# A change to a kernel

A Trainium2 kernel in Tile. Each change is traced through the code before it is run; then its result is given, and at the end why.

## The inputs

From the reference program:

~~~python
D_MODEL = 1024
BATCH = 1
SEQ = 1024
DEPTH = 2
N_MIXERS = 2
RWKV_HEAD = 64
RWKV_HEADS = D_MODEL // RWKV_HEAD
DECAY_LORA = 64
AAA_LORA = 64
MV_LORA = 32
GATE_LORA = 160
GN_EPS = 64e-5
N_RWKV_BRANCHES = 6
ATT_HEADS = 16
QK_HEAD = 64
V_HEAD = 64
Q_LORA = 256
KV_LORA = 128
IDX_HEADS = 8
IDX_DIM = 64
TOPK_MAX = 256
Q_BLOCK = 128
DSA_IN = Q_LORA + KV_LORA + IDX_DIM + IDX_HEADS
REL_BUCKETS = 32
REL_MAX_DIST = 128
D_FF = 2816
CONV_W = 3
DN_ALPHA = (2 * DEPTH) ** 0.25
DN_BETA = (8 * DEPTH) ** -0.25
LN_EPS = 1e-5
kernel_name = "hybrid_rwkv7_dsa_convffn_deepnorm"
~~~

The reference program's inputs, by name, type and shape:

~~~text
x: float32 [1, 1024, 1024]
ln_g: float32 [2, 2, 1024]
ln_b: float32 [2, 2, 1024]
rwkv_mix: float32 [1, 6, 1024]
rwkv_w_rkv: float32 [1, 3, 1024, 1024]
rwkv_w0: float32 [1, 1024]
rwkv_w1: float32 [1, 1024, 64]
rwkv_w2: float32 [1, 64, 1024]
rwkv_a0: float32 [1, 1024]
rwkv_a1: float32 [1, 1024, 64]
rwkv_a2: float32 [1, 64, 1024]
rwkv_v0: float32 [0, 1024]
rwkv_v1: float32 [0, 1024, 32]
rwkv_v2: float32 [0, 32, 1024]
rwkv_g1: float32 [1, 1024, 160]
rwkv_g2: float32 [1, 160, 1024]
rwkv_k_k: float32 [1, 1024]
rwkv_k_a: float32 [1, 1024]
rwkv_r_k: float32 [1, 16, 64]
rwkv_lnx_g: float32 [1, 1024]
rwkv_lnx_b: float32 [1, 1024]
rwkv_w_o: float32 [1, 1024, 1024]
dsa_w_in: float32 [1, 1024, 456]
dsa_q_norm_g: float32 [1, 256]
dsa_kv_norm_g: float32 [1, 128]
dsa_w_uq: float32 [1, 256, 1024]
dsa_w_uk: float32 [1, 16, 64, 128]
dsa_w_uv: float32 [1, 16, 128, 64]
dsa_w_qidx: float32 [1, 256, 512]
dsa_kidx_g: float32 [1, 64]
dsa_kidx_b: float32 [1, 64]
dsa_w_o: float32 [1, 1024, 1024]
rel_bias: float32 [32, 16]
ffn_w_up: float32 [2, 1024, 5632]
ffn_conv_w: float32 [2, 3, 5632]
ffn_conv_b: float32 [2, 5632]
ffn_w_down: float32 [2, 2816, 1024]
~~~

## The kernel

This version passes the check below. Parts that the changes do not touch are left out, as marked.

~~~python
import math
from contextlib import ExitStack, nullcontext
import concourse.bass as bass
import concourse.tile as tile
from concourse import mybir
F32 = mybir.dt.float32
F32R = mybir.dt.float32r
BF16 = mybir.dt.bfloat16
AF = mybir.ActivationFunctionType
ALU = mybir.AluOpType
AX = mybir.AxisListType
D = 1024
T = 1024
KT = 8
E05 = math.exp(-0.5)
ALPHA = 4.0 ** 0.25
LN_EPS = 1e-5
GN_EPS = 64e-5
F_FF = 2816
NF = F_FF // 128
V_MIX, V_W0, V_A0, V_KK, V_KA, V_RK = 0, 48, 56, 64, 72, 80
V_CW, V_CB = 88, 88 + 2 * 3 * 44
V_END = V_CB + 2 * 44
B_LG, B_LB, B_LN = 0, 1, 2
class Ctx:
    pass
class Rows:
    def __init__(self, pool, name):
        self.tiles = [pool.tile([128, D], F32, name=f"{name}_{i}") for i in range(8)]
    def __getitem__(self, idx):
        r, c = idx if isinstance(idx, tuple) else (idx, slice(None))
        return self.tiles[r.start // 128][:, c]
def f32(ap):
    return ap.bitcast(F32)
def split(k, raw, hi, lo, hi_eng="a", lo_eng="p"):
    nc = k.nc
    if hi_eng == "a":
        nc.scalar.copy(hi, raw)
    elif hi_eng == "v":
        nc.vector.tensor_copy(hi, raw)
    else:
        nc.gpsimd.tensor_scalar(hi, raw, 1.0, 0.0, ALU.mult, ALU.add)
    eng = nc.vector if lo_eng == "v" else nc.gpsimd
    eng.tensor_tensor(lo, raw, f32(hi), ALU.subtract)
def mm3(k, ps, lhs, rhs, start, stop, **kw):
    mm = k.nc.tensor.matmul
    mm(ps, lhs[0], rhs[0], start=start, stop=False, **kw)
    mm(ps, lhs[0], rhs[1], start=False, stop=False, **kw)
    mm(ps, lhs[1], rhs[0], start=False, stop=stop, **kw)
def rstd_of(k, pool, var, n, eps, scale=1.0, tag="rs"):
    nc = k.nc
    ve = pool.tile([128, n], F32, name="ve", tag=tag + "v", bufs=2)
    nc.vector.tensor_scalar(ve, var, scale, eps, ALU.mult, ALU.add)
    rs = pool.tile([128, n], F32, name="rs", tag=tag + "r", bufs=2)
    nc.gpsimd.tensor_tensor(rs, ve, k.mhalf[:, :n], ALU.pow)
    return rs
def layer_norm_rows(k, pool, res, g, b, out, eng="pp", sums=None, junk=None):
    nc = k.nc
    def tiny(name, n=1):
        return pool.tile([128, n], F32, name=name, tag=name, bufs=2)
    ve, rs, nm = tiny("lnve"), tiny("lnrs"), tiny("lnnm")
    if sums is None:
        st, mv = tiny("lnst", 12), tiny("lnmv", 2)
# ... lines 64 to 84 left out
def load_rows(k, pool, idx, tag, bufs):
    t = pool.tile([128, D], F32, name=f"row{idx}", tag=tag, bufs=bufs)
    k.nc.sync.dma_start(t, k.bvec[idx : idx + 1, :].to_broadcast([128, D]))
    return t
def wsplit(k, u, ap, n=512, lo_eng="v", raw=None):
    raw = (raw or u)("wr")[:, :n]
    lo, hi = u("wl", F32R)[:, :n], u("wh", F32R)[:, :n]
    k.nc.sync.dma_start(raw, ap)
    split(k, raw, hi, lo, "a", lo_eng)
    return hi, lo
def out_z(k, acc, Z, z, g):
    zt = [z(tt, g) for tt in range(4)]
    for i in range(4):
        pt = acc("zt")
        for tt in range(4):
            k.nc.tensor.transpose(pt[:, tt * 128 : (tt + 1) * 128], zt[tt][:, i * 128 : (i + 1) * 128], k.ident)
        split(k, pt, Z[:, 0, i], Z[:, 1, i], "a", "v")
    return Z
def residual(k, r, src, row, ch, ps):
    k.nc.sync.dma_start(r, src[row : row + 128, ch * 512 : (ch + 1) * 512])
    k.nc.vector.scalar_tensor_tensor(r, r, ALPHA, ps, ALU.mult, ALU.add)
def norm_store(k, pool, r, lnw, dst, row, eng="pp", **kw):
    layer_norm_rows(k, pool, r, *lnw, r, eng, **kw)
    for ch in range(2):
        k.nc.sync.dma_start(dst[row : row + 128, ch * 512 : (ch + 1) * 512], r[ch])
# ... lines 110 to 130 left out
    def w_of(kt, ch, u, lo_eng):
        return wsplit(k, u, w_ap[kt * 128 : (kt + 1) * 128, ch * 512 : (ch + 1) * 512], lo_eng=lo_eng, raw=raw)
    def part(tt, ch, kt, w):
        Zk = Z[kt // 4][:, :, kt % 4, tt * 128 : tt * 128 + 128]
        mm3(k, a[tt, ch], (Zk[:, 0], Zk[:, 1]), w, kt == 0, kt == KT - 1)
# ... lines 136 to 163 left out
def run(gen, n=1 << 30):
    for _ in range(n):
        if next(gen, gen) is gen:
            return
def interleave(main, n, *sides):
    done = [0] * len(sides)
    for i, _ in enumerate(main):
        for j, (side, m) in enumerate(sides):
            want = min(m, -(-m * (i + 1) // n))
            run(side, want - done[j])
            done[j] = want
    for side, m in sides:
        run(side)
def chain(*gens):
    for g in gens:
        yield from g
def once(f, *args):
    f(*args)
    yield
class Pools:
    def __init__(self, tc):
        self.tc, self.open = tc, {}
    def add(self, name, **kw):
        cm = self.tc.tile_pool(name=name, bufs=1, reuse_waits="tile", **kw)
        pool = cm.__enter__()
        self.open[id(pool)] = cm
        return pool
    def psum(self, name, **kw):
        return self.add(name, space=bass.MemoryType.PSUM, **kw)
    def close(self, *pools):
        for p in pools:
            self.open.pop(id(p)).__exit__(None, None, None)
CFG = {'order': 'k0 r0 a0 A0 v0 x1 l0 l1 x0 d0 b0 i0 w0 W0 r1 d1', 'da': 'p', 'db': 'p', 'kk': 'p', 'uv': 'a', 'go': 'v', 'gz': 'p', 'wr': 'pppv', 'wk': 'vp', 'wv': 'pv', 'xl': 'ppp', 'xp': 'vppppppp', 'p1': 'q0 w q5 i4 t1 at i5', 'n1': 27, 'n2a': 26, 'n2b': 19, 'n3': 20, 'n4': 12, 'qp': 2, 'lag': 2, 'cm': 'pppp', 'phc': 'aaaa', 'olc': 'a', 'qm': 'av', 'quq': 'p', 'quk': 'v', 'sh': 16, 'tc': 'a', 'kve': 'a', 'cB': 'a', 'cU': 'a', 'cY': 'a', 'cV': 'aaaa', 'cR': 'aaaa', 'cT': 'a', 'cM': 'a', 'cUV': 'v', 'sq': 'a', 'kkE': 'a', 'pfl': 'n', 'l2': 'v', 'l1': 'v', 'wo0': 'vppvppvp', 'wl': 'ppvv', 'wl2': 'v', 'wl3': 'vv', 'gz2': 'v', 'yq': 'a', 'pfo': 0, 'pf0': 0, 'pf1': 1, 'pf2': 2, 'dwo0': 'pppppppp', 'dwl': 'vvvv', 'dwl2': 'v', 'dwl3': 'vv', 'tke': 'av', 'rt': 'f2 l0 z f0 f1 p0 p2 l1 f3 p1 p3 p4 l2 l4 l5 l3', 'dt': 'l0 a z l1 p0 p4 p2 p3 p1 l5 l2 l3 l4', 'eT1': 'pvpvvvpv', 'eT3': 'pvpvpppv', 'fs0': 'x0 x1 y1 y0 x2 y2 x3 y3 r0 r1 u0 r3 u3 r2 u4 u6 u2 u7 u5 u1', 'fs1': 'x0 y0 x1 x3 y1 x2 y2 r0 u0 y3 r1 r2 u1 r3 u3 u4 u2 u5 u6 u7', 'eT2': 'vvvvvvvv', 'e22': 'vvvvvvvv', 'eR': 'vvvvvvvv', 'tkp': 'vv', 'kvs': 1, 'ln0': 'pp', 'ln1': 'vv', 'ln2': 'pppppppv', 'ln3': 'pppppppv', 'ln4': ['pp', 'pp'], 'gl': 2, 'ga': '0g1g', 'dl0': 'pppppvppp'}
CP = lambda k, n: k.nc.vector.tensor_copy if n == "v" else k.nc.scalar.copy
def rwkv(k, src, dst):
    nc, tc = k.nc, k.tc
    E = lambda n: nc.vector if CFG[n] == "v" else nc.gpsimd
    pools = Pools(tc)
    P_, M_ = pools.add("rw", side="left"), pools.add("rwm", side="left")
    PS = pools.psum("rwps")
    DR = k.dram
    zs = Rows(DR, "zs")
    gsc = DR.tile([2, 160, 512], F32, name="gsc")
    def u(name, dt=F32):
        return P_.tile([128, 512], dt, name=name, tag="u", bufs=k.NU)
    def t(name, dt=F32):
        return M_.tile([128, 512], dt, name=name, tag="t", bufs=5)
    def w4(name, shape):
        return P_.tile(shape, F32, name=name, tag="w", bufs=1)
    def acc(name):
        return PS.tile([128, 512], F32, name=name, tag="acc", bufs=4)
    def mi(name):
        return PS.tile([128, 512], F32, name=name, tag="mi", bufs=1)
    def ud(name):
        return PS.tile([128, 512], F32, name=name, tag="ud", bufs=1)
    def stp(name):
        return PS.tile([128, 512], F32, name=name, tag="st", bufs=2)
    maskA = M_.tile([128, 128], F32, name="maskA")
    nc.sync.dma_start(maskA, k.c_maskA)
    selB = M_.tile([40, 4, 128], F32R, name="selB")
# ... lines 224 to 226 left out
    bsel = M_.tile([128, 2], F32, name="bsel")
    nc.sync.dma_start(bsel, k.c_bsel)
    smask = M_.tile([128, 512], F32, name="smask")
    nc.vector.memset(smask, 1.0)
    nc.vector.memset(smask.rearrange("p (c i) -> p c i", i=64)[:, :, 0:1], 0.0)
    omka = M_.tile([128, 8], F32, name="omka")
    nc.vector.tensor_scalar(omka, k.vec[:, V_KA : V_KA + 8], -1.0, 1.0, ALU.mult, ALU.add)
    omm = M_.tile([128, 48], F32, name="omm")
    nc.vector.tensor_scalar(omm, k.vec[:, V_MIX : V_MIX + 48], -1.0, 1.0, ALU.mult, ALU.add)
    SB = [M_.tile([128, 4, 2, 64], F32, name=f"S{g}") for g in range(2)]
    for z in SB:
        nc.gpsimd.memset(z, 0.0)
    halo = M_.tile([128, 8], F32, name="halo")
    nc.gpsimd.memset(halo, 0.0)
    st = {}
    un = {}
    def load_x(hf):
        xT = P_.tile([128, 8, 513], F32, name="xT", tag="xT", bufs=1)
# ... lines 245 to 261 left out
        st[hf] = dict(xT=xT)
    def mixed(hf, kt, n, xx=None, eng="p"):
        xT = st[hf]["xT"]
        xm, lo, hi = t("xm"), u("xml", F32R), u("xmh", F32R)
        c = V_MIX + 8 * n + kt
        mix = k.vec[:, c : c + 1]
        if xx is not None:
            nc.vector.scalar_tensor_tensor(xm, xx, mix, xT[:, kt, 1:513], ALU.mult, ALU.add)
        else:
            nc.scalar.activation(xm, xT[:, kt, 1:513], AF.Copy, scale=omm[:, c - V_MIX : c - V_MIX + 1])
            nc.vector.scalar_tensor_tensor(xm, xT[:, kt, 0:512], mix, xm, ALU.mult, ALU.add)
        split(k, xm, hi, lo, "a", eng)
        return hi, lo
    def wtile(ap, n=512, lo_eng="v"):
        return wsplit(k, u, ap, n, lo_eng, raw)
    def raw(name):
        return P_.tile([128, 512], F32, name=name, tag="raw", bufs=3)
    def lora1(hf):
# ... lines 280 to 290 left out
        hw = M_.tile([128, 512], F32R, name="hw", tag="hw", bufs=1)
# ... lines 292 to 295 left out
        ha = M_.tile([128, 512], F32R, name="ha", tag="ha", bufs=1)
# ... lines 297 to 305 left out
        st[hf].update(hw=hw, ha=ha)
    ahead = {}
    PF = [CFG['pf0'], CFG['pf1'], CFG['pf2']]
    def operands(hf, n, g, kt):
        w = wtile(
            k.w_rkv[n, kt * 128 : (kt + 1) * 128, g * 512 : (g + 1) * 512],
            lo_eng=(p_ := CFG[("wr", "wk", "wv")[n]])[kt % len(p_)],
        )
        return w, mixed(hf, kt, n, None, CFG["xp"][kt])
    def prefetch(hf, n, g, m):
        for kt in range(m):
            ahead[hf, n, g, kt] = operands(hf, n, g, kt)
    def proj(hf, n, g, token_major):
        a = [acc("pa") for _ in range(4)]
        for kt in range(KT):
            w, xm = ahead.pop((hf, n, g, kt), None) or operands(hf, n, g, kt)
            f, e = kt == 0, kt == KT - 1
            for m in range(4):
                sl = slice(m * 128, (m + 1) * 128)
                if token_major:
                    mm3(k, a[m], (xm[0][:, sl], xm[1][:, sl]), w, f, e)
                else:
                    mm3(k, a[m], (w[0][:, sl], w[1][:, sl]), xm, f, e)
        return a
    def vproj(hf, g):
        a = proj(hf, 2, g, True)
        if g == 0 and CFG["pfl"] == "n":
            prefetch(hf, 0, 1, PF[0])
        v = un[hf, g]["v"] = []
        for tt in range(4):
            v.append(M_.tile([128, 512], F32, name="v", tag="v", bufs=4))
            CP(k, CFG["cV"][tt])(v[tt], a[tt])
    def slot(ap, x):
        return ap.rearrange("p (c x i) -> p c x i", x=2, i=64)[:, :, x, :]
    def v2(ap):
        return ap.rearrange("p (c i) -> p c i", i=64)
    def lora2(hf, g):
        h_ = st[hf]
        AR = P_.tile([128, 4, 1024], F32, name="AR", tag="AR", bufs=2)
# ... lines 345 to 360 left out
    def decays(hf, g):
        s = un[hf, g]
        AR, sg = s["AR"], s["sg"]
        BK = P_.tile([128, 4, 1024], F32, name="BK", tag="BK", bufs=1)
        PC = M_.tile([128, 4, 8], F32, name="PC", tag="PC", bufs=2)
# ... lines 366 to 383 left out
    def head_sums(ps, src_, i):
        for tt in range(4):
            nc.tensor.matmul(
                ps[:, tt, 2 * i : 2 * i + 2], src_[:, tt * 128 : (tt + 1) * 128], bsel, start=True, stop=True
            )
    def kproj(hf, g):
        s = un[hf, g]
        AR, BK = s["AR"], s["BK"]
# ... lines 392 to 412 left out
        rn = M_.tile([128, 4, 8], F32, name="rn", tag="rn", bufs=1)
# ... lines 414 to 418 left out
        rnb = M_.tile([40, 512], F32R, name="rnb", tag="rnb", bufs=1)
# ... lines 420 to 426 left out
    def bonus(hf, g):
        s = un[hf, g]
        AR, BK = s["AR"], s["BK"]
        bon = M_.tile([128, 4, 8], F32, name="bon", tag="bon", bufs=2)
# ... lines 431 to 442 left out
    def rproj(hf, g):
        AR = un[hf, g]["AR"]
        a = proj(hf, 0, g, False)
        prefetch(hf, 1, g, PF[1])
        for i in range(4):
            CP(k, CFG["cR"][i])(slot(AR[:, i], 1), v2(a[i]))
    def prep(hf, g, half):
        s = un[hf, g]
        AR, BK = s["AR"], s["BK"]
        if half == 0:
            s["MA"], s["B"] = [], []
        for c in range(4 * half, 4 * half + 4):
            cs = slice(128 * c, 128 * c + 128)
            if c % 4 == 0:
                MA = M_.tile([128, 4, 8, 128], F32, name="MA", tag="MA", bufs=2)
# ... lines 458 to 468 left out
            B = M_.tile([128, 4, 128], F32, name="B", tag="B", bufs=8)
# ... lines 470 to 474 left out
    def invert(hf, g):
        s = un[hf, g]
        Ln = [m.rearrange("p c a i -> p (c a) i") for m in s["MA"]]
        Lt = P_.tile([128, 32, 32], F32, name="Lt", tag="Lt", bufs=1)
# ... lines 479 to 484 left out
        tmp = M_.tile([128, 256], F32, name="ltmp")
# ... lines 486 to 496 left out
        for sub in range(2):
            L = Ln[sub]
            TX = w4("TX", [128, 32, 32])
# ... lines 500 to 518 left out
    def uv_fill(hf, g, c):
        s = un[hf, g]
        if c == 0:
            s["UV"] = []
            s["lgb"] = [M_.tile([128, 512], F32, name=n, tag=n, bufs=1) for n in ("lg", "lb")]
# ... lines 524 to 528 left out
        UV = M_.tile([128, 8, 64], F32, name="UV", tag="UV", bufs=2)
# ... lines 530 to 537 left out
    def wkv(hf, g, c):
        s = un[hf, g]
        MA, B, AR = s["MA"][c // 4][:, c % 4], s["B"][c], s["AR"]
        q, tt = c % 2, c // 2
        if q == 0:
            s["y"] = M_.tile([128, 512], F32, name="y", tag="y", bufs=2)
        S = SB[g]
        UV = s["UV"].pop(0) if c else uv_fill(hf, g, 0)
# ... lines 546 to 556 left out
        U0 = M_.tile([128, 8, 64], F32, name="U0", tag="U0", bufs=1)
        CP(k, CFG["cU"])(U0[64:], sp[:64])
        ups = PS.tile([128, 8, 64], F32, name="ups", tag="ud", bufs=1)
# ... lines 560 to 562 left out
        dps = PS.tile([128, 4, 64], F32, name="dps", tag="ud", bufs=1)
# ... lines 564 to 567 left out
        for h in range(2):
            hs = slice(64 * h, 64 * h + 64)
            nc.vector.tensor_tensor(S[hs, :, h], S[hs, :, h], dps[hs], ALU.add)
            last = nc.vector.tensor_tensor(
                S[hs, :, h], S[hs, :, h], s["PC"][hs, :, c : c + 1].to_broadcast([64, 4, 64]), ALU.mult
            )
        for i in range(8):
            r0 = 64 if i == 0 else 0
            nc.tensor.matmul(
                sp[64:, i], MA[r0:, i, 64:], UV[r0:, i], start=False, stop=True, skip_group_check=True
            )
# ... lines 579 to 585 left out
    def gnorm(hf, g, tt):
# ... lines 587 to 589 left out
        mu = M_.tile([128, 8], F32, name="mu", tag="gnm", bufs=3)
        nc.vector.tensor_reduce(mu, y3, AX.X, ALU.add)
        nc.vector.tensor_scalar(mu, mu, -1.0 / 64, None, ALU.mult)
        nc.vector.tensor_tensor(y3, y3, mu[:, :, None].to_broadcast([128, 8, 64]), ALU.add)
        sq = M_.tile([128, 512], F32, name="ysq", tag="tg", bufs=1)
        if CFG["yq"] == "a":
# ... lines 596 to 598 left out
        vs = M_.tile([128, 8], F32, name="vs", tag="gvs", bufs=3)
        nc.vector.tensor_reduce(vs, sq.rearrange("p (a v) -> p a v", v=64), AX.X, ALU.add)
        s["gn"] = y, rstd_of(k, M_, vs, 8, GN_EPS, 1.0 / 64, tag="gn")
    def gnorm_out(hf, g, tt, after):
        s = un[hf, g]
        y, rs = s["gn"]
        y3 = y.rearrange("p (a v) -> p a v", v=64)
        z = s["v"][tt]
        with tc.issue_after(after.ins) if after is not None else nullcontext():
            nc.vector.tensor_tensor(y3, y3, rs[:, :, None].to_broadcast([128, 8, 64]), ALU.mult)
            E("go").tensor_tensor(y, y, s["lgb"][0], ALU.mult)
            E("gz").tensor_tensor(z, z, y, ALU.add)
        row = (hf * 4 + tt) * 128
        nc.sync.dma_start(zs[row : row + 128, 512 * g : 512 * g + 512], z)
    def post(hf):
# ... lines 614 to 624 left out
        def z(tt, g, acc=acc):
# ... lines 626 to 638 left out
            mm3(k, gp, (gh[:, tsl], gl[:, tsl]), (g2h, g2l), True, False)
            nc.tensor.matmul(gp, gs[:, tsl], g2s, start=False, stop=True)
            nc.vector.tensor_tensor(zt, zt, gp, ALU.mult)
            return zt
        def prep_z(g, tag, bufs, acc=acc):
            Z = P_.tile([128, 2, 4, 512], F32R, name="Z", tag=tag, bufs=bufs)
            return out_z(k, acc, Z, lambda tt, g: z(tt, g, acc), g)
        lnw = lambda: [load_rows(k, P_, B_LN + i, t_, 1) for i, t_ in enumerate(("w", "Lt"))]
        def res():
            if hf and k.rows:
                r = k.rows()
                return [r[:, :512], r[:, 512:]]
            return [u("res"), u("res")]
        def finish(Z):
# ... lines 653 to 656 left out
            def wlate(name, dt=F32):
                if not spare:
                    room = P_.tile([128, 8, 512], F32R, name="wl", tag="AR", bufs=2)
                    spare.extend(room[:, i] for i in range(8))
                return spare.pop(0)
            return out_proj_last(
                k, P_, u, raw, acc, lambda name: first.pop(0)(name), wlate, 8, res, Z, k.w_wo, src, dst, hf, lnw
            )
        return prep_z, finish
# ... lines 666 to 709 left out
STRASSEN = {"11": "11", "12": "21", "S2": "T2", "S1": "T1", "S3": "T3", "S4": "22", "22": "T4"}
def ffn(k, layer, src, dst):
# ... lines 712 to 714 left out
    P_ = pools.add(f"ffp{layer}", side=near)
    L_ = N_ = None
    bufs = {"P": (3, 12), "L": (4, 0), "N": (0, 6)} if layer == 0 else {"P": (2, 12), "L": (5, 0), "N": (0, 7)}
    hd = [k.dram.tile([2, 128, T], F32, name=f"hd{layer}_{i}") for i in range(NF // 2)]
    def t4(name, dt=F32, pool=None, shape=(128, 1024)):
        pool = pool or P_
        return pool.tile(list(shape), dt, name=name, tag="t", bufs=bufs["P" if pool is P_ else "N"][1])
    def big(name, pool, shape=(128, 2, 4, 512), dt=F32R):
        return pool.tile(list(shape), dt, name=name, tag="big", bufs=bufs["P" if pool is P_ else "L"][0])
    def sm(name):
        return N_.tile([128, 2, 512], F32, name=name, tag="sm", bufs=3)
    def sub(o, a, b, eng=None):
        (eng or nc.vector).tensor_tensor(o, a, b, ALU.subtract)
    X, raws = {}, {}
    def eng(n):
        return nc.vector if n == "v" else nc.gpsimd
    def x_T(tt, ps):
        pool = P_ if tt < 4 else L_
        xr = xrs.pop(tt, None)
        if xr is None:
            xr = t4(f"xr{tt}")
# ... lines 736 to 741 left out
        for g in range(2):
            pt = ps()
            for i in range(4):
                kt = 4 * g + i
                nc.tensor.transpose(pt[:, i * 128 : (i + 1) * 128], xr[:, kt * 128 : (kt + 1) * 128], k.ident)
            pv.append(pt.rearrange("p (a b) -> p a b", a=4))
        def put(n, v, lo_eng):
            split(k, v, X[n][:, 0, :, sl], X[n][:, 1, :, sl], "a", lo_eng)
        if tt < 4:
            raws[tt] = t4("raw", shape=(128, 2, 4, 128))
            for g, n in enumerate(("11", "21")):
                put(n, pv[g], "v")
                nc.gpsimd.tensor_tensor(
                    raws[tt][:, g], f32(X[n][:, 0, :, sl]), f32(X[n][:, 1, :, sl]), ALU.add
                )
# ... lines 757 to 768 left out
    def x_rest(tt):
        sl = slice(128 * tt, 128 * tt + 128)
        for i, n in enumerate(("T3", "T4")):
            split(k, raws[tt][:, i], X[n][:, 0, :, sl], X[n][:, 1, :, sl], "a", CFG["eT3"][4 * layer + tt])
    W = {}
    def w_load(f, pool=None):
        W[f] = {}
        for j, c in enumerate((f, NF + f)):
            wr = t4("wr", pool=pool)
            nc.sync.dma_start(
                wr.rearrange("p (a b) -> p a b", a=8),
                k.w_up[layer].rearrange("(a p) c -> p a c", p=128)[:, :, c * 128 : (c + 1) * 128],
            )
            for i in range(2):
                W[f][f"{j + 1}{i + 1}"] = wr[:, 512 * i : 512 * i + 512]
# ... lines 784 to 799 left out
    def w_mm(ps, f, n, x, start, stop):
        o = W[f].pop("o" + n)
        for kt in range(4):
            cs = slice(128 * kt, 128 * kt + 128)
            mm3(
                k, ps, (o[:, 0, cs], o[:, 1, cs]), (X[x][:, 0, kt], X[x][:, 1, kt]), start and kt == 0,
                stop and kt == 3, skip_group_check=True,
            )
    P = {}
    def bank(name, pool=None):
        return (pool or PX).tile([128, 512], F32, name=name, tag="b", bufs=4)
# ... lines 811 to 844 left out
    def gated(f):
        u = P.pop(f)["u"]
        gate, val = conv(u[0], f), conv(u[1], NF + f)
        nc.scalar.activation(gate, gate, AF.Silu)
        nc.vector.tensor_tensor(val, val, gate, ALU.mult)
        nc.sync.dma_start(hd[f // 2][f % 2], val)
# ... lines 851 to 854 left out
        def row():
            r = xrs[4 + len(xrs)] = t4("xr")
            return r
# ... lines 858 to 861 left out
    for tt in range(4):
        if psum:
            run(x_T(tt, lambda: psum("pt")))
        yield
    k.rows = None
    L_, N_ = pools.add(f"ffl{layer}", side=far), pools.add(f"ffn{layer}", side=far)
    PX, PY = pools.psum(f"ffpx{layer}", side="left"), pools.psum(f"ffpy{layer}", side="right")
    if not psum:
        for tt in range(4):
            run(x_T(tt, lambda: bank("pt")))
        for n in ("11", "12"):
            w_op(0, n)
# ... lines 874 to 879 left out
    def x_part(o):
        if o == "r":
            return x_rest(rest.pop(0))
        if o == "y":
            return run(half.pop(0))
        half.append(x_T(more.pop(0), lambda: bank("pt", two[0])))
        run(half[-1], 1)
        two.reverse()
# ... lines 888 to 892 left out
    AHEAD = 4
# ... lines 894 to 916 left out
    NPAIR = NF // 2
# ... lines 918 to 921 left out
    acc = []
    R = {}
    def d_load(p):
        r = R[p] = dict(raw=big("raw", P_ if p in in_P else L_, (128, 8, 512), F32))
        raw = r["raw"]
        nc.sync.dma_start(raw[:, 0:4].rearrange("p (f a) c -> p f (a c)", f=2), hd[p].rearrange("f p c -> p f c"))
        nc.sync.dma_start(
            raw[:, 4:8].rearrange("p (f a) c -> p f (a c)", f=2),
            k.w_down[layer, p * 256 : (p + 1) * 256, :].rearrange("(f p) c -> p f c", p=128),
        )
# ... lines 932 to 950 left out
        at = {"11": slice(0, 5, 4), "12": slice(2, 7, 4), "S3": slice(1, 6, 4), "S4": slice(2, 8, 5), "22": slice(3, 7, 3)}
        split(k, raw[:, at[n]] if n in at else r["q"], hi, lo, "a", lo_eng)
    def add_to(hf, tt, ch, ps, first):
        o = acc[hf][:, tt, 512 * ch : 512 * ch + 512]
        nc.vector.scalar_tensor_tensor(o, o, ALPHA if first else 1.0, ps, ALU.mult, ALU.add)
    B_ = {}
# ... lines 957 to 981 left out
    def d_ops(j):
        if j < len(dsteps) and j not in done:
            done.add(j)
            gi, n = dsteps[j]
            for i, p in enumerate(groups[gi]):
                d_op(p, n, N_ if i == 2 else P_, CFG["dl0"][3 * j + i] if j < 3 else "v" if i == 2 and n in ("11", "12", "S4") else "p")
    hs = []
    def tail_op(f):
        if layer == 1 and f == NF - 1:
            room = [t4("to", F32R, N_) for _ in range(4)]
        else:
            room = big("to", L_, (128, 4, 1024))
            room = [room[:, i] for i in range(4)]
        for i, ap in enumerate((hd[f // 2][f % 2], k.w_down[layer, f * 128 : (f + 1) * 128, :])):
            raw = t4("tr")
            nc.sync.dma_start(raw, ap)
            split(k, raw, room[2 * i], room[2 * i + 1], "a", "p")
        hs.append(room)
    late = [NF - CFG["gl"] + i for i in range(CFG["gl"])]
    for j, (gi, n) in enumerate(dsteps):
        for x in CFG["ga"] if j == 0 else "":
            if x == "g":
                gated(late.pop(0))
            else:
                d_ops(int(x))
# ... lines 1007 to 1011 left out
        if j == 0:
            while late:
                gated(late.pop(0))
        if gi == ng - 1 and n in ("S2", "S3", "S4") and (i := ("S2", "S3", "S4").index(n)) < len(tail):
            tail_op(tail[i])
# ... lines 1017 to 1021 left out
    for z in range(2):
        if layer == 0:
            lnw.append(L_.tile([128, D], F32, name=f"lnw{z}"))
        else:
            lnw.append(sm("lnw").rearrange("p a b -> p (a b)"))
        i = B_LN + 4 * layer + 2 + z
        nc.sync.dma_start(lnw[z], k.bvec[i : i + 1, :].to_broadcast([128, D]))
    if layer == 0:
        pools.close(P_, N_, PY)
        yield
    for tt in range(8):
        tsl = slice(128 * tt, 128 * tt + 128)
        r = [acc[tt // 4][:, tt % 4, 512 * ch : 512 * ch + 512] for ch in range(2)]
        sums = L_.tile([128, 2], F32, name="lns", tag="lns", bufs=2)
# ... lines 1036 to 1043 left out
        kw = {} if layer else dict(sums=sums, junk=L_.tile([128, 512], BF16, name="lnj", tag="lnj", bufs=1))
# ... lines 1045 to 1048 left out
def dsa(k, src, dst):
    nc, tc = k.nc, k.tc
    TOPK = 256
    NEG = -1e30
    pools = Pools(tc)
    P_, T_, PL = pools.add("dsp", side="right"), pools.add("dst", side="right"), pools.psum("dspl", side="right")
    zs = Rows(k.dram, "zd")
    def u(name, dt=F32):
        return P_.tile([128, 512], dt, name=name, tag="u", bufs=6)
    def tagged(pool, tag, bufs, cols=512):
        return lambda name, dt=F32: pool().tile([128, cols], dt, name=name, tag=tag, bufs=bufs)
    p_, m_ = lambda: P_, lambda: M_
    qr, ph_, qw = tagged(p_, "qr", 2), tagged(p_, "ph", 3), tagged(m_, "qw", 4)
    cm_, ol_ = tagged(m_, "cm", 3, 256), tagged(m_, "ols", 1)
    def w4(name, shape=(128, 1024), dt=F32):
        return P_.tile(list(shape), dt, name=name, tag="tmp", bufs=8)
    def ps_tile(tag, name):
        bufs = {"l": 4, "tp": 2, "o": 1, "ol": 1}[tag]
        return (PL if tag == "l" else PS).tile([128, 512], F32, name=name, tag=tag, bufs=bufs)
    def acc(name):
        return ps_tile("l", name)
    def big(name, shape):
        return P_.tile(list(shape), F32R, name=name, tag="big", bufs=3)
    def small(name, n, dt=F32, bufs=4, pool=None):
        return (pool or M_).tile([128, n], dt, name=name, tag=name, bufs=bufs)
    rows = {}
    def x_load(tt):
        rows[tt] = []
        for g in range(2):
            xr = u("xr")
            nc.sync.dma_start(xr, src[tt * 128 : tt * 128 + 128, 512 * g : 512 * g + 512])
            rows[tt].append(xr)
    wqk = k.dram.tile([8, 2, 128, 512], F32, name="wqk")
    uq = T_.tile([128, 8, 256], F32, name="uq", tag="toep", bufs=1)
    nc.sync.dma_start(uq, k.w_uq.rearrange("p (h c) -> p h c", h=8))
    for h4 in range(2):
        uk = u("uk")
        nc.sync.dma_start(uk, k.w_uk[:, 512 * h4 : 512 * h4 + 512])
        for g in range(2):
            gs = slice(64 * g, 64 * g + 64)
            for kt in range(2):
                ps = acc("wqk")
                for h in range(4):
                    hc = slice(128 * h, 128 * h + 128)
                    nc.tensor.matmul(
                        ps[:, hc], uq[gs, 4 * h4 + h, 128 * kt : 128 * kt + 128], uk[gs, hc], start=True, stop=True
                    )
# ... lines 1096 to 1102 left out
    for kt in range(KT):
        wt = w4("win", (128, 2, 512), F32R)
        raw = qr("wr")
        nc.sync.dma_start(raw[:, :456], k.w_in[kt * 128 : (kt + 1) * 128, :])
        split(k, raw[:, :456], wt[:, 0, :456], wt[:, 1, :456], "a", "pv"[kt % 2])
        win.append(wt)
    grow = ph_("grow")
    nc.sync.dma_start(grow, k.dsa_rows[0:1, :].to_broadcast([128, 512]))
    kv = P_.tile([128, 8, 128], F32, name="kv")
    widx = P_.tile([128, 8, 8], F32, name="widx")
    yield
    xt, hts = {}, {}
    def x_T(tt):
        if tt % 2 == 0:
            xt[tt // 2] = big("X", (128, 2, 8, 256))
        X = xt[tt // 2]
        for g in range(2):
            pt = acc("pt")
            for i in range(4):
                nc.tensor.transpose(
                    pt[:, i * 128 : (i + 1) * 128], rows[tt][g][:, i * 128 : (i + 1) * 128], k.ident
                )
            pv = pt.rearrange("p (a b) -> p a b", a=4)
# ... lines 1126 to 1128 left out
    def w_in(t8):
        X = xt[t8 // 2]
# ... lines 1131 to 1137 left out
        va = small("va", 3, pool=P_)
        junk = qr("junk")
        nc.scalar.activation(junk[:, :256], ps[:, :256], AF.Square, scale=1.0 / 16, accum_out=va[:, 0:1])
        nc.scalar.activation(
            junk[:, 256:384], ps[:, 256:384], AF.Square, scale=128.0 ** -0.5, accum_out=va[:, 1:2]
        )
        st = small("st", 6, pool=P_)
        nc.vector.bn_stats(st, ps[:, 384:448])
        mv = small("mv", 2, pool=P_)
        nc.vector.bn_aggr(mv, st)
        nc.vector.tensor_scalar(va[:, 0:2], va[:, 0:2], 1e-6, None, ALU.add)
        nc.vector.tensor_scalar(va[:, 2:3], mv[:, 1:2], LN_EPS, None, ALU.add)
        rs = small("rs3", 3, pool=P_)
        nc.gpsimd.tensor_tensor(rs, va, k.mhalf[:, :3], ALU.pow)
        if t8 == 0:
            hts[8] = T_.tile([128, 4, 512], F32, name="hn", tag="wq", bufs=1)
        hn = hts[t8] = hts[8][:, t8] if t8 < 4 else u("hn")
        nc.vector.scalar_tensor_tensor(hn[:, :256], ps[:, :256], rs[:, 0:1], grow[:, :256], ALU.mult, ALU.mult)
        nc.vector.scalar_tensor_tensor(
            hn[:, 256:384], ps[:, 256:384], rs[:, 1:2], grow[:, 256:384], ALU.mult, ALU.mult
        )
        nc.vector.tensor_scalar(hn[:, 384:448], ps[:, 384:448], mv[:, 0:1], rs[:, 2:3], ALU.subtract, ALU.mult)
        nc.vector.tensor_scalar(widx[:, t8, :], ps[:, 448:456], 8.0 ** -0.5 * 0.125, None, ALU.mult)
        nc.vector.tensor_tensor(hn[:, 384:448], hn[:, 384:448], grow[:, 384:448], ALU.mult)
        nc.vector.tensor_tensor(hn[:, 384:448], hn[:, 384:448], grow[:, 448:512], ALU.add)
        nc.vector.tensor_copy(hn[:, 448:512], hn[:, 384:448])
        if CFG["kve"] == "a":
            return nc.scalar.copy(kv[:, t8], hn[:, 256:384])
        return (nc.vector if CFG["kve"] == "v" else nc.gpsimd).tensor_scalar(kv[:, t8], hn[:, 256:384], 1.0, 0.0, ALU.mult, ALU.add)
    def h_T(t8):
        pt = acc("ht")
        for i in range(4):
            nc.tensor.transpose(pt[:, i * 128 : (i + 1) * 128], hts[t8][:, i * 128 : (i + 1) * 128], k.ident)
        pv = pt.rearrange("p (a b) -> p a b", a=4)
        ksl = slice(128 * t8, 128 * t8 + 128)
        nc.scalar.copy(XTh[:, :, ksl], pv)
        nc.vector.tensor_tensor(XTl[:, :, ksl], pv, f32(XTh[:, :, ksl]), ALU.subtract)
    done = [None]
    LAG = CFG['lag']
# ... lines 1177 to 1182 left out
    def early(n):
        for _ in range(n):
            f, tt = pend.pop(0)
            r = f(tt)
            if f is w_in:
                done[0] = r
# ... lines 1189 to 1193 left out
    M_, PS = pools.add("dsm", side="left"), pools.psum("dsps", side="left")
    XTh = M_.tile([128, 4, 1024], F32R, name="XTh")
    XTl = M_.tile([128, 4, 1024], F32R, name="XTl")
# ... lines 1197 to 1199 left out
    def w_in_rest():
        early(1)
        yield
        for tt in (4, 5):
            h_T(tt)
        early(1)
        yield
        for tt in (6, 7):
            h_T(tt)
        yield
    wq_ = T_.tile([128, 4, 512], F32R, name="wq", tag="wq", bufs=1)
    wq = []
    for kt in range(2):
        raw = qr("wr")
        nc.sync.dma_start(raw, k.w_qidx[kt * 128 : (kt + 1) * 128, :])
        wq.append((wq_[:, 2 * kt], wq_[:, 2 * kt + 1]))
        split(k, raw, *wq[kt], "a", "p")
    c31 = M_.tile([128, 16], F32, name="c31")
    nc.sync.dma_start(c31, k.c31[0:1, :].to_broadcast([128, 16]))
    toep = []
    def load_toep(g, after):
        t_ = T_.tile([128, 8, 256], F32, name="toep", tag="wq" if g else "toep", bufs=1)
        toep.append(t_)
        nc.sync.dma_start(t_, k.toep[:, 8 * g : 8 * g + 8])
        for h in range(0, 8, 2):
            with tc.issue_after(after.ins):
                nc.gpsimd.tensor_tensor(
                    t_[:, h : h + 2], t_[:, h : h + 2],
                    c31[:, 8 * g + h : 8 * g + h + 2, None].to_broadcast([128, 2, 256]), ALU.subtract,
                )
    load_toep(0, done[0])
    wuv = M_.tile([128, 16, 64], F32, name="wuv")
    nc.sync.dma_start(wuv, k.w_uv)
    cmask = M_.tile([128, 256], F32, name="cmask")
    nc.gpsimd.memset(cmask, 0.0)
    nc.gpsimd.affine_select(
        cmask[:, 128:], cmask[:, 128:], pattern=[[-1, 128]], compare_op=ALU.is_ge, fill=NEG, base=0,
        channel_multiplier=1,
    )
    QS = {}
    def qidx(lo, n):
        QS[lo] = big("QS", (128, 8, n))
        for m in range(4):
            cs = slice(128 * m, 128 * m + 128)
            ps = acc("qi")
            for kt in range(2):
                mm3(
                    k, ps[:, :n], (wq[kt][0][:, cs], wq[kt][1][:, cs]),
                    (XTh[:, kt, lo : lo + n], XTl[:, kt, lo : lo + n]), kt == 0, kt == 1,
                )
            for j in range(2):
                q_, pj = QS[lo][:, 2 * m + j], ps[64 * j : 64 * j + 64, :n]
                nc.scalar.copy(q_[:64], pj)
                if j:
                    nc.scalar.copy(q_[64:], pj)
                    nc.vector.tensor_tensor(q_[64:], pj, f32(q_[64:]), ALU.subtract)
                else:
                    nc.vector.tensor_tensor(q_[64:], pj, f32(q_[:64]), ALU.subtract)
    sc = {}
    def indexer(b):
        W = 128 * (b + 1)
        s = M_.tile([128, W], F32, name=f"sc{b}")
        sc[b] = s
        lo = 256 if b < 4 else 512
        qs = slice(128 * b - lo, 128 * b - lo + 128)
        for n0 in range(0, W, 512):
            n1 = min(W, n0 + 512)
            n = n1 - n0
            for h in range(8):
                ps = acc("si")
                q_ = QS[lo][:, h, qs]
                nc.tensor.matmul(ps[:, :n], q_, XTh[:, 3, n0:n1], start=True, stop=False)
                nc.tensor.matmul(ps[:, :n], q_, XTl[:, 3, n0:n1], start=False, stop=True)
                r = u("relu")
                nc.scalar.activation(r[:, :n], ps[:, :n], AF.Relu)
                if h == 0:
                    nc.vector.tensor_scalar(s[:, n0:n1], r[:, :n], widx[:, b, 0:1], 0.0, ALU.mult, ALU.add)
                else:
                    nc.vector.scalar_tensor_tensor(
                        s[:, n0:n1], r[:, :n], widx[:, b, h : h + 1], s[:, n0:n1], ALU.mult, ALU.add
                    )
                yield
        nc.gpsimd.affine_select(
            s[:, W - 128 :], s[:, W - 128 :], pattern=[[-1, 128]], compare_op=ALU.is_ge, fill=-3e38, base=0,
            channel_multiplier=1,
        )
    I16, U16, I32 = mybir.dt.int16, mybir.dt.uint16, mybir.dt.int32
    def topk(blocks):
        tag = f"_{blocks[0]}"
        st = []
        def cj():
            return M_.tile([128, 1024], I16, name="cj", tag="cj", bufs=2)
        def tiny(s, name, dt=F32):
            return M_.tile([128, 1], dt, name=f"{name}{s['i']}{tag}")
        def half(s, dt, i):
            return sc[s["b"]].bitcast(dt).rearrange("p (a b) -> p a b", b=2)[:, :, i]
        def search(s, keys, first, lim):
            W, act, cnt, v = s["W"], s["act"], s["cnt"], s["v"]
            c = s["c"]
            nc.vector.memset(c, 0.5 - first if act else float(first))
            for bit in range(15, -1, -1):
                if act:
                    with tc.high_priority():
                        nc.scalar.activation(cj()[:, :W], keys, AF.Sign, bias=c, accum_out=cnt)
                else:
                    nc.vector.tensor_scalar(cj()[:, :W], keys, c, None, ALU.is_ge, ALU.add, accum_out=cnt)
                e = nc.vector if CFG["tkp"][s["i"]] == "v" else nc.gpsimd
                e.tensor_scalar(v, cnt, lim, 0.5, ALU.is_lt, ALU.subtract)
                e.tensor_scalar(c, v, float(1 << bit) * (1 if act else -1), c, ALU.mult, ALU.add)
                yield
            nc.vector.tensor_scalar(c, c, -1.0 if act else 1.0, 0.0 if act else -0.5, ALU.mult, ALU.add)
        def block(s):
            W, act = s["W"], s["act"]
            h = s["h"] = M_.tile([128, 1024], I16, name="top", tag=f"top{s['i']}", bufs=1)[:, :W]
            lk = M_.tile([128, 1024], U16, name="low", tag=f"low{s['i']}", bufs=1)[:, :W]
# ... lines 1315 to 1342 left out
            nc.vector.tensor_scalar(need, need, -1.0, float(TOPK), ALU.mult, ALU.add)
            eq, cum = w4("eq")[:, :W], w4("cum")[:, :W]
            nc.vector.tensor_scalar(eq, key, pf, None, ALU.is_equal)
            nc.vector.tensor_tensor_scan(cum, eq, eq, 0.0, ALU.add, ALU.max)
# ... lines 1347 to 1353 left out
        for _ in range(33):
# ... lines 1355 to 1358 left out
    def qabs(pr, g):
        Q = big("Q", (128, 2, 8, 256))
# ... lines 1361 to 1386 left out
    live = {}
    def logits(b, g, g4):
        W = 128 * (b + 1)
        near = min(W, 256)
        far = W - near
        Q = qa[b // 2, g]
# ... lines 1393 to 1397 left out
        for h4 in range(4):
            h = 4 * (2 * g + g4) + h4
            p = w4("p")
            mn = small("mn", 4, bufs=8)
            cm = cm_("cm")
            mk = sc[b][:, far:] if b >= 2 else cmask[:, 256 - near :]
            (nc.vector if CFG["cm"][h4] == "v" else nc.gpsimd).tensor_tensor(cm[:, :near], mk, toep[g][:, h % 8, 256 - near :], ALU.add)
            segs = []
            for n0 in range(0, W, 512):
                n1 = min(W, n0 + 512)
                ps = acc("lg")
                mm3(
                    k, ps[:, : n1 - n0], (Q[:, 0, h % 8, qs], Q[:, 1, h % 8, qs]), (XTh[:, 2, n0:n1], XTl[:, 2, n0:n1]),
                    True, True,
                )
                if n0 < far:
                    e = min(n1, far)
                    segs.append((n0, e, ps[:, : e - n0], sc[b][:, n0:e]))
                if n1 > far:
                    a = max(n0, far)
                    segs.append((a, n1, ps[:, a - n0 : n1 - n0], cm[:, a - far : n1 - far]))
            for i, (a, e, pv, mv_) in enumerate(segs):
                nc.vector.tensor_tensor_reduce(
# ... lines 1421 to 1429 left out
    def kv_split():
        for i in range(2):
            hi = M_.tile([128, 512], F32R, name="kvh", tag=f"top{i}", bufs=1)
            lo = M_.tile([128, 512], F32R, name="kvl", tag=f"low{i}", bufs=1)
            split(k, kv[:, 4 * i : 4 * i + 4].rearrange("p a b -> p (a b)"), hi, lo, "a", "p")
            kvs.append((hi, lo))
    def values(b, g, g4):
# ... lines 1437 to 1442 left out
        for kt in range(b + 2):
            if kt <= b:
                tp = ps_tile("tp", "tp")
                for h4 in range(4):
                    nc.tensor.transpose(
                        tp[:, 128 * h4 : 128 * h4 + 128], pt[h4][:, 128 * kt : 128 * kt + 128], k.ident
                    )
                if kvs:
                    ph[kt] = ph_("ph", F32R), M_.tile([128, 512], F32R, name="pl", tag="cj", bufs=2)
# ... lines 1452 to 1458 left out
            elif kt:
                nc.tensor.matmul(ol, kv[:, kt - 1], ph[kt - 1], start=kt == 1, stop=kt == b + 1)
        ols = ol_("ols")
        (nc.vector.tensor_copy if CFG["olc"] == "v" else nc.scalar.copy)(ols, ol)
        for h4 in range(4):
            c0 = 64 * (4 * g4 + h4)
            nc.tensor.matmul(
                ops[:, c0 : c0 + 64], ols[:, 128 * h4 : 128 * h4 + 128], wuv[:, 4 * (2 * g + g4) + h4, :], start=True,
                stop=True,
            )
        if g4 == 1:
# ... lines 1470 to 1472 left out
            nc.vector.tensor_tensor(
                zt.rearrange("p (a v) -> p a v", v=64), ops.rearrange("p (a v) -> p a v", v=64),
                ri[:, :, None].to_broadcast([128, 8, 64]), ALU.mult,
            )
            if (b, g) == (7, 1):
# ... lines 1478 to 1480 left out
    def z_of(hf, g, ps):
        def z(tt, g):
            if (4 * hf + tt, g) == (7, 1):
                return live["z"]
            zt = u("zt")
            row = (hf * 4 + tt) * 128
            nc.sync.dma_start(zt, zs[row : row + 128, 512 * g : 512 * g + 512])
            return zt
        return out_z(k, ps, big("Z", (128, 2, 4, 512)), z, g)
    def res():
        r = k.rows() if k.rows else w4("res")
        return [r[:, :512], r[:, 512:]]
    def lnw():
        return [load_rows(k, P_, B_LN + 4 + i, "tmp", 8) for i in range(2)]
    units = [(2 * pr + bb, g, g4) for pr in range(4) for g in range(2) for bb in range(2) for g4 in range(2)]
    def attention(u0, u1, n1):
        for n in range(u0, u1):
            if n == 0:
                logits(*units[0])
            if n % 4 == CFG["qp"] and n // 4 < 7:
                qabs((n // 4 + 1) // 2, (n // 4 + 1) % 2)
                yield
            if n + 1 < n1:
                logits(*units[n + 1])
                yield
            values(*units[n])
            yield
    win_rest = w_in_rest()
    def mix(main, *sides):
        done = [0] * len(sides)
        for i, _ in enumerate(main):
            for j, (side, m, n) in enumerate(sides):
                want = min(m, -(-m * (i + 1) // n))
                run(side, want - done[j])
                done[j] = want
        for side, m, n in sides:
            run(side)
# ... lines 1518 to 1521 left out
    run(indexer(3))
    parts = dict(w=lambda: win_rest, q0=lambda: once(qabs, 0, 0), q5=lambda: once(qidx, 512, 512), t1=lambda: once(load_toep, 1, done[0]),
                 i4=lambda: once(run, indexer(4)), i5=lambda: once(run, indexer(5)), at=lambda: attention(0, 7, 8))
    mix(chain(*[parts[x]() for x in CFG["p1"].split()]), (topk([2, 3]), 33, CFG["n1"]))
    mix(
        chain(attention(7, 8, 9), attention(8, 15, 16)),
# ... lines 1528 to 1535 left out
    Z = [z_of(0, g, acc) for g in range(2)]
# ... lines 1537 to 1541 left out
    def wlate(name, dt=F32):
        if name == "wr":
            return u(name)
        if not spare:
            room = [big("wl", (128, 8, 512))] + [
                T_.tile([128, 4, 512], F32R, name="wl", tag=t_, bufs=1) for t_ in ("toep", "wq")
            ]
            for t_ in room + [w4("wl", (128, 2, 512), F32R) for _ in range(4)]:
                spare.extend(t_[:, i] for i in range(t_.shape[1]))
        return spare.pop(0)
    Z = [z_of(1, 0, acc)]
    post1 = out_proj_last(
        k, T_, u, None, acc, lambda name: ps_tile(next(last), name), wlate, 12, res, Z, k.w_wo2, src, dst, 1, lnw
    )
    tp = k.psum = lambda name: ps_tile("tp", name)
    for o in CFG["dt"].split():
        if o == "a":
# ... lines 1559 to 1568 left out
_INS = ["x", "w_rkv", "w_l1", "w_w2", "w_a2", "w_g2", "w_g2s", "w_wo", "w_up", "w_down", "w_in", "w_qidx", "w_uq", "w_uk", "w_uv", "w_wo2", "toep", "c31",
        "dsa_rows", "vecs", "bvec", "c_ident", "c_maskA",
        "c_selB", "c_bsel"]
_BUCKET_STARTS = [0, 1, 2, 3, 4, 5, 6, 7, 8, 9, 10, 11, 12, 13, 14, 15, 16, 19, 21, 24, 27, 31, 35, 40, 46, 52, 59, 67,
                  77, 87, 99, 113]
def host_layout(i):
    import numpy as np
    A = lambda n: np.asarray(i[n])
# ... lines 1577 to 1601 left out
    )[None, :]
    fm = lambda v: np.asarray(v).reshape(-1, 128).T
    cols = [fm(A("rwkv_mix")[0])]
    cols += [fm(A("rwkv_" + n)[0]) for n in ("w0", "a0", "k_k", "k_a", "r_k")]
# ... lines 1606 to 1616 left out
    o["c_maskA"] = np.tile(np.concatenate([lt, le], 1), (2, 1))
# ... lines 1618 to 1626 left out
def setup(tc, args, es):
# ... lines 1628 to 1633 left out
    k.dram = es.enter_context(tc.tile_pool(name="scratch", bufs=1, space=bass.MemoryType.DRAM))
    C = es.enter_context(tc.tile_pool(name="consts", bufs=1, reuse_waits="tile"))
    k.ident = C.tile([128, 128], F32, name="ident")
    k.nc.sync.dma_start(k.ident, k.c_ident)
    k.vec = C.tile([128, V_END], F32, name="vec")
    k.nc.sync.dma_start(k.vec, k.vecs)
    k.mhalf = C.tile([128, 16], F32, name="mhalf")
    k.nc.gpsimd.memset(k.mhalf, -0.5)
    return k
def trunk(tc, *args):
    with ExitStack() as es:
        k = setup(tc, args[:-1], es)
        out = args[-1]
        x1, x2, x3 = (Rows(k.dram, f"x{i}") for i in (1, 2, 3))
        drive([rwkv(k, k.x, x1), ffn(k, 0, x1, x2), dsa(k, x2, x3), ffn(k, 1, x3, out)])
def drive(phases):
    for i, ph in enumerate(phases):
        next(ph)
        if i:
            for _ in phases[i - 1]:
                next(ph)
            if i < len(phases) - 1:
                next(ph)
    run(phases[-1])
def kernel(**inputs):
# ... lines 1659 to 1666 left out
    for name in _INS:
        a = _np.ascontiguousarray(host[name])
        arrays[f"in_{name}_dram"] = a
        args.append(nc.dram_tensor(f"in_{name}_dram", a.shape, _mybir.dt.from_np(a.dtype), kind="ExternalInput").ap())
    args.append(nc.dram_tensor("out_0_dram", (T, D), F32, kind="ExternalOutput").ap())
# ... lines 1672 to 1676 left out
~~~

## The check

Each version is built for the chip and then run in the instruction-level simulator with its race detector on. The run must end, and the outputs must be finite and agree with the reference within bounds. A version can fail by a data race, a semaphore race, a deadlock, NaN or inf, wrong values, a read of memory that it has not written, or a refusal by the build. The simulator fills memory that was never written with NaN and refuses most reads of bytes that still belong to an earlier tile. Tile gives a tile its slot at its first write; tiles of one tag take their slots in the order in which the code first writes them, while other ready work may be reordered; a deadlock over slots is found when the kernel is built. The race detector takes semaphore waits and drains, with what follows from them, as order. Queue order serves between TensorE's matmuls and transposes, except in the row-tile case below; on another engine it does not order a compute instruction's write after an earlier compute instruction's read, whatever the distance. It also counts as data races, when nothing orders them, two engines on one PSUM bank and 32-partition quadrant, reads included; two matmuls from different row tiles of one tiling mode into one bank and quadrant; and two Pool instructions in which different Q7 cores both read or both write the same 16 partitions, the cores being counted from each operand's start partition. A wait on an engine's compute instruction covers its earlier compute instructions. Most reads of SBUF or PSUM bytes last written under another tensor's name are refused, padding included.

## Change 1, to the kernel above

~~~diff
--- before.py
+++ after.py
@@ -1256,29 +1256,36 @@
                 else:
                     nc.vector.tensor_tensor(q_[64:], pj, f32(q_[:64]), ALU.subtract)
     sc = {}
+    dg_ = lambda name: w4(name).rearrange("p (a b) -> p a b", a=8)
     def indexer(b):
         W = 128 * (b + 1)
         s = M_.tile([128, W], F32, name=f"sc{b}")
         sc[b] = s
         lo = 256 if b < 4 else 512
         qs = slice(128 * b - lo, 128 * b - lo + 128)
+        dg = dg_("dg")
+        nc.gpsimd.tensor_tensor(
+            dg, k.ident[:, None, :].to_broadcast([128, 8, 128]), widx[:, b, :, None].to_broadcast([128, 8, 128]), ALU.mult
+        )
         for n0 in range(0, W, 512):
             n1 = min(W, n0 + 512)
             n = n1 - n0
+            tot, rs = acc("st"), {}
+            def weigh(h):
+                nc.tensor.matmul(tot[:, :n], dg[:, h], rs.pop(h)[:, :n], start=h == 0, stop=h == 7)
             for h in range(8):
                 ps = acc("si")
                 q_ = QS[lo][:, h, qs]
                 nc.tensor.matmul(ps[:, :n], q_, XTh[:, 3, n0:n1], start=True, stop=False)
                 nc.tensor.matmul(ps[:, :n], q_, XTl[:, 3, n0:n1], start=False, stop=True)
-                r = u("relu")
+                r = rs[h] = u("relu")
                 nc.scalar.activation(r[:, :n], ps[:, :n], AF.Relu)
-                if h == 0:
-                    nc.vector.tensor_scalar(s[:, n0:n1], r[:, :n], widx[:, b, 0:1], 0.0, ALU.mult, ALU.add)
-                else:
-                    nc.vector.scalar_tensor_tensor(
-                        s[:, n0:n1], r[:, :n], widx[:, b, h : h + 1], s[:, n0:n1], ALU.mult, ALU.add
-                    )
+                if h >= 2:
+                    weigh(h - 2)
                 yield
+            weigh(6)
+            weigh(7)
+            nc.vector.tensor_copy(s[:, n0:n1], tot[:, :n])
         nc.gpsimd.affine_select(
             s[:, W - 128 :], s[:, W - 128 :], pattern=[[-1, 128]], compare_op=ALU.is_ge, fill=-3e38, base=0,
             channel_multiplier=1,
~~~

### Trace

1. The diff, in order.
 - `dg_` is a new helper: a `w4` tile, tag "tmp", 8 bufs, [128, 1024] F32, viewed as [128, 8, 128].
 - At the head of `indexer(b)`, a Pool `tensor_tensor` fills `dg` with `k.ident` times `widx[:, b, :]`, both broadcast.
 - Per key segment there is one `acc("st")` tile `tot` (PSUM tag "l", 4 bufs), a dict `rs`, and a closure `weigh(h)`, which is an fp32 matmul of `dg[:, h]` and relu tile h into `tot[:, :n]`.
 - Relu tiles (tag "u", 6 bufs) now live until `weigh(h)`, which is issued two heads later.
 - The Vector multiply-adds are removed. After head 7 come `weigh(6)`, `weigh(7)` and a Vector copy of `tot` into `s[:, n0:n1]`.

2. Arithmetic. `dg[p, h, q]` is `ident[p, q] * widx[p, b, h]`. A matmul gives lhsT.T @ rhs, so `tot[q, j]` receives `widx[q, b, h] * r[q, j]`. `start=h == 0` and `stop=h == 7` bracket eight terms in head order. Off-diagonal factors are zeros against finite relu values. F32 against F32 is a pairing that the kernel already issues (`uq` with `uk`). The sum matches the old one up to rounding.

3. Operands of the Pool write. Both inputs and the output lie in SBUF, so the bar on Pool access to PSUM is not met. Shapes are [128, 8, 128] on all three, and all 1024 columns of `dg` are written, so no stale byte would be read. `widx[:, b, :]` is written by `w_in(b)`, which the removed Vector instructions needed at the same place. This closes.

4. Closure variables. `weigh` binds `tot`, `rs` and `n` late. They change only at the next `n0`, after `weigh(7)` of the current one. For b = 3: W = 512, one segment, n = 512, and heads 0 to 7 pop in order 0 to 7. For b = 4: W = 640, with segments of 512 and 128. `tot` is at most 512 fp32, which is one bank. This closes.

5. PSUM. `tot` and each `si` tile have separate banks, so the `start` of an `si` matmul clears no bits of `tot`. The Trainium skill's PSUM page says that such a clear covers the one 2 KiB bank in the quadrants written. The Vector copy follows `weigh(7)` by a tracked dependency. No collision is found.

6. Slots of "tmp". Question: which tiles hold the 8 slots when `dg` is first written? The loop `for kt in range(KT)` runs `wt = w4("win", (128, 2, 512), F32R)` eight times and `win.append(wt)`. Each is 2 * 512 * 4 = 4096 bytes per partition, in tag "tmp". So `win[0]` to `win[7]` take all 8 slots. They are freed only after the last `w_in`, since the input projection contracts over all 8 kt tiles. (The matmul lines of `w_in` are left out; a 1024-deep contraction with D = 1024 uses every kt.)

7. When does the last `w_in` come? `w_in_rest` does `early(1)`, then `h_T(4)` and `h_T(5)`, then `early(1)`, then `h_T(6)` and `h_T(7)`. `early` pops from `pend` and calls `f(tt)`, and `h_T(7)` needs `hts[7]`, which `w_in(7)` sets. So at least one `w_in` sits in the second `early(1)`. `win_rest = w_in_rest()` only creates the generator. Among the printed lines its body first runs as part "w" of `CFG["p1"]`, whose order is 'q0 w q5 i4 t1 at i5'. The line `run(indexer(3))` stands before that `mix`. Lines 1518 to 1521 are left out; nothing printed shows them advancing `win_rest`.

8. In the earlier code `indexer(3)` touched no "tmp" tile; the first ones after `win` were `p` in `logits` and `eq`/`cum` late in `topk`. The added `dg` of `indexer(3)` is therefore a ninth "tmp" tile, first written in code order while some `win` tiles still have readers ahead.

9. Can reordering rescue it, by scheduling the later `w_in` before `dg`? Work that is ready may move, so the later `w_in` must be followed. It accumulates in a PSUM tile; its printed reads of `ps` fit the accumulator tiles, and the "l" tag is the only pool open when `w_in` first runs (`PS` is opened later, after `early` is defined). So that `ps` is a "l" tile.

10. Order within "l": tiles of one tag are first written in code order. `indexer(3)` first-writes si0, si1, si2, then `tot` (at `weigh(0)`, after relu 2), then si3 to si7. The `ps` of the remaining `w_in` comes after them all. `tot` is first written by `weigh(0)`, which reads `dg`. The cycle is:
 - `dg` waits for a "tmp" slot, hence for the last reader of a `win` tile;
 - that reader is the remaining `w_in`, whose `ps` must follow `tot` in tag "l";
 - `tot` waits for `weigh(0)`, which waits for `dg`.
 Every edge is fixed, so no reordering breaks it.

11. A second edge, outside the cycle, points the same way. The remaining `hn = u("hn")` (t8 of 4 or more) follows the relu tiles in tag "u". Relu 0 is freed only by `weigh(0)`. With 6 slots and 8 relus, and `hn` tiles 4 and 5 possibly still held, relu production stalls as well.

12. Later indexers. `indexer(4)` runs whole after "w". `indexer(5)` follows `at` with the four `p` tiles of unit 7 live, so `dg` is a fifth. Beside attention, `dg` could make nine with two units of `p`, yet `values(n)` needs neither "l" nor "tmp" and can release four. No fault there.

13. Weighing. Values, legality, banks and initialisation hold. The met fault is the slot cycle at `dg` of `indexer(3)` (or of an earlier indexer), which does not depend on the schedule and would be found while Tile allots slots. What could undo it is only that unseen lines 1518 to 1521 drain `win_rest` first; the printed part "w" speaks against that. The forecast is a deadlock at build.

Verdict before the run: it deadlocks (chance of passing: 10 in 100).

### Result

The version deadlocked.

~~~text
DeadlockException: Deadlock detected!
Tile dg_14418 (needed by I-14419, InstTensorTensor from kernel.py::1267) is waiting for a slot of tag 'tmp' of pool 'dsp' (bufs=8); all of that tag's slots are held by win_13491, win_13496, win_13501, win_13506, win_13511, win_13516, win_13521, win_13526.
Tile cm_14960 (needed by I-14961, InstTensorTensor from kernel.py::1411) is waiting for a slot of tag 'cm' (without tag= or offset=, a tile's tag is its name) of pool 'dsm' (bufs=3); all of that tag's slots are held by cm_14930, cm_14940, cm_14950.
Tile wh_14628 (needed by I-14630, InstDMACopy from kernel.py::1375) is waiting for a slot of tag 'qw' of pool 'dsm' (bufs=4); all of that tag's slots are held by wh_14590, wh_14594, wl_14591, wl_14595.
Tile toep_14905 (needed by I-14906, InstDMACopy from kernel.py::1223) is waiting for a slot of tag 'wq' of pool 'dst' (bufs=1); all of that tag's slots are held by wq_14298.
If the tiles on a line above must be live at the same time, raise bufs= for their tag or give some of them another tag.
  line 1679, in kernel: with _tile.TileContext(nc) as tc:
~~~

## Trying a fix

Steps 6 to 10 found this fault: `dg_14418`, written at line 1267, waits for a slot of 'tmp' while `win_13491` to `win_13526` hold all 8. This repair takes room outside 'tmp' until part "w": two [128, 512] tiles of `qw`, whose printed users come later.

~~~diff
--- before.py
+++ after.py
@@ -1257,5 +1257,11 @@
                     nc.vector.tensor_tensor(q_[64:], pj, f32(q_[:64]), ALU.subtract)
     sc = {}
-    dg_ = lambda name: w4(name).rearrange("p (a b) -> p a b", a=8)
+    def dg_(b):
+        if b < 4:
+            halves = [qw("dg") for _ in range(2)]
+        else:
+            d = w4("dg")
+            halves = [d[:, :512], d[:, 512:]]
+        return [d.rearrange("p (a b) -> p a b", a=4) for d in halves]
     def indexer(b):
         W = 128 * (b + 1)
@@ -1264,8 +1270,10 @@
         lo = 256 if b < 4 else 512
         qs = slice(128 * b - lo, 128 * b - lo + 128)
-        dg = dg_("dg")
-        nc.gpsimd.tensor_tensor(
-            dg, k.ident[:, None, :].to_broadcast([128, 8, 128]), widx[:, b, :, None].to_broadcast([128, 8, 128]), ALU.mult
-        )
+        dg = dg_(b)
+        for i in range(2):
+            nc.gpsimd.tensor_tensor(
+                dg[i], k.ident[:, None, :].to_broadcast([128, 4, 128]),
+                widx[:, b, 4 * i : 4 * i + 4, None].to_broadcast([128, 4, 128]), ALU.mult,
+            )
         for n0 in range(0, W, 512):
             n1 = min(W, n0 + 512)
@@ -1273,5 +1281,5 @@
             tot, rs = acc("st"), {}
             def weigh(h):
-                nc.tensor.matmul(tot[:, :n], dg[:, h], rs.pop(h)[:, :n], start=h == 0, stop=h == 7)
+                nc.tensor.matmul(tot[:, :n], dg[h // 4][:, h % 4], rs.pop(h)[:, :n], start=h == 0, stop=h == 7)
             for h in range(8):
                 ps = acc("si")
~~~

For blocks below 4 `dg` no longer waits for `win`, and its two `qw` tiles are released before `qabs` needs all four. Later blocks keep 'tmp', free after part "w". No slot count grows. The risk left is in the later indexers: `tot` holds one of four 'l' slots across yields, and left-out lines of `qabs` may want all four; `dg` also shares 'tmp' with `p`, though `values` can free those. A pass is more likely than not. Chance of passing: 70 in 100.

The patched version passed the check.

The run confirms that the weights' deadlock is gone and that "tmp" serves the later blocks; it was not made on a chip. The patch cures the fault and keeps the weighing on TensorE, with one Pool write split in two. It gives up room in `qw`, where `qabs` may wait. No printed line of code takes a `qw` tile, so "whose printed users come later" leans on the failing message: its line 1375, in the left-out part of `qabs`, waits for a `qw` slot behind `wh` and `wl` tiles numbered after `dg_14418`. Other users in left-out lines are not ruled out. A tag of its own, space permitting, was another place.

## Why change 1 failed

Once all slots of a tag are held, a new tile gets one only when an earlier tile of the tag is released, so if the releases of all the holders themselves wait on the new tile, none ever comes; the check's rules on tags give this. Before the change `indexer` took no "tmp" tile: the Vector multiply-adds read `widx` directly, so an indexer could run while the input projection still held its weights.

On a chip. The build stops while the instructions are being ordered, so no program exists and nothing reaches a chip.

The trace in hindsight. Steps 6 to 10 decided it. The result confirms the holders by name.

Step 8 is not proved in full: parts of `qabs` and `topk` are left out. Step 12 is borne out as far as the patched version goes, since its blocks from 4 on still take `dg` from "tmp" and the build finds no cycle.

The `ps` of `w_in` being a tag "l" tile (steps 9 and 10) and the reading of lines 1518 to 1521 rested on left-out lines. The result settles that `win` was still held when a `dg` was due; it does not print the "l" edge or which indexer owns that `dg`. Steps 8 and 10 name `indexer(3)`, but `topk([2, 3])` needs `sc[2]`, so an `indexer(2)` most likely stands in lines 1518 to 1521; its `dg` would then be the ninth "tmp" tile, with the same cycle.

To carry over. When a change takes a new tile from a shared tag, count the tiles already holding its slots at that place in code order, and find whether their last readers are issued later behind something that needs the new tile.
